# A change to a kernel

A Trainium2 kernel in raw Bass for eight cores. Each change is traced through the code before it is run; then its result is given, and at the end why.

## The inputs

From the reference program:

~~~python
D_MODEL = 2048
BATCH = 1
SEQ = 512
DEPTH = 1
DEC_BATCH = 8
DEC_SEQ = 16
PAST_LEN = 1024
CHUNK = 64
HEAD_DIM = 128
H_FOX = 8
H_BAND = 8
W_FOX = H_FOX * HEAD_DIM
W_BAND = H_BAND * HEAD_DIM
LEFT_CHUNKS = 8
BAND_CHUNKS = LEFT_CHUNKS + 1
BAND_WINDOW = LEFT_CHUNKS * CHUNK
REL_MAX = 128
Q_BLOCK = 128
N_KEYS = 128
N_EXPERTS = N_KEYS * N_KEYS
PEER_HEADS = 8
PEER_TOPK = 16
PEER_QDIM = 256
PEER_HALF = PEER_QDIM // 2
PEER_BLOCK = 128
EPS = 1e-6
FORGET_BIAS = 3.0
ADA_SCALE = 0.5
C_IN = 3 * W_FOX + H_FOX + 3 * W_BAND + 2 * D_MODEL
kernel_name = 'fox_band_peer_adaln_streaming_step'
_drawn_inputs = setup_inputs
def setup_inputs(seed: int = 0) -> dict:
    key = jax.random.key(seed)
    ks = jax.random.split(key, 24)
    nrm = lambda k, shape, s: jax.random.normal(k, shape, jnp.float32) * s
    band_len = min(BAND_WINDOW, PAST_LEN)
    return {
        'x_prompt': nrm(ks[0], (BATCH, SEQ, D_MODEL), 1.0),
        'x_sample': nrm(ks[1], (DEC_BATCH, DEC_SEQ, D_MODEL), 1.0),
        'c_prompt': nrm(ks[2], (BATCH, D_MODEL), 1.0),
        'c_sample': nrm(ks[3], (DEC_BATCH, D_MODEL), 1.0),
        'cache_fox_k': nrm(ks[4], (DEPTH, DEC_BATCH, PAST_LEN, H_FOX, HEAD_DIM), 1.0),
        'cache_fox_v': nrm(ks[5], (DEPTH, DEC_BATCH, PAST_LEN, H_FOX, HEAD_DIM), 1.0),
        'cache_fox_logf': jax.nn.log_sigmoid(FORGET_BIAS + nrm(ks[6], (DEPTH, DEC_BATCH, PAST_LEN, H_FOX), 1.0)),
        'cache_band_k': nrm(ks[7], (DEPTH, DEC_BATCH, band_len, H_BAND, HEAD_DIM), 1.0),
        'cache_band_v': nrm(ks[8], (DEPTH, DEC_BATCH, band_len, H_BAND, HEAD_DIM), 1.0),
        'w_ada': nrm(ks[9], (DEPTH, D_MODEL, 6 * D_MODEL), ADA_SCALE * D_MODEL ** -0.5),
        'b_ada': nrm(ks[10], (DEPTH, 6 * D_MODEL), 0.01),
        'norm_mix': 1.0 + nrm(ks[11], (DEPTH, D_MODEL), 0.01),
        'norm_ffn': 1.0 + nrm(ks[12], (DEPTH, D_MODEL), 0.01),
        'w_in': nrm(ks[13], (DEPTH, D_MODEL, C_IN), D_MODEL ** -0.5),
        'b_forget': FORGET_BIAS + nrm(ks[14], (DEPTH, H_FOX), 0.5),
        'rel_bias': nrm(ks[15], (DEPTH, H_BAND, 2 * REL_MAX + 1), 0.5),
        'w_branch_fox': nrm(ks[16], (DEPTH, W_FOX, D_MODEL), W_FOX ** -0.5),
        'w_branch_band': nrm(ks[17], (DEPTH, W_BAND, D_MODEL), W_BAND ** -0.5),
        'w_out': nrm(ks[18], (DEPTH, D_MODEL, D_MODEL), D_MODEL ** -0.5),
        'w_query': nrm(ks[19], (DEPTH, D_MODEL, PEER_HEADS * PEER_QDIM), D_MODEL ** -0.5),
        'sub_keys': nrm(ks[20], (DEPTH, PEER_HEADS, 2, N_KEYS, PEER_HALF), PEER_HALF ** -0.5),
        'expert_u': nrm(ks[21], (DEPTH, N_EXPERTS, D_MODEL), D_MODEL ** -0.5),
        'expert_v': nrm(ks[22], (DEPTH, N_EXPERTS, D_MODEL), 1.0),
        'norm_final': 1.0 + nrm(ks[23], (D_MODEL,), 0.01),
    }
def setup_inputs(seed=0):
    import zlib
    import numpy as np
    out = dict(_drawn_inputs(seed))
    spreads = {}
    factors = {'cache_fox_logf': 13.344,
     'cache_band_k': 2.686,
     'norm_mix': 5.972,
     'norm_ffn': 11.108,
     'rel_bias': 2.801,
     'norm_final': 33.128}
    for name, (base, spread) in spreads.items():
        noise = np.random.default_rng([zlib.crc32(name.encode()), seed]).standard_normal(out[name].shape)
        drawn = base * np.exp(spread * noise) if base else spread * noise
        out[name] = __import__('jax').numpy.asarray(drawn.astype(out[name].dtype))
    for name, factor in factors.items():
        out[name] = (out[name] * factor).astype(out[name].dtype)
    return out
~~~

## The kernel

This version passes the check below. Parts that the changes do not touch are left out, as marked.

~~~python
from contextlib import ExitStack
import numpy as np
import concourse.bass as bass
from concourse import mybir
F32 = mybir.dt.float32
F32R = mybir.dt.float32r
U32 = mybir.dt.uint32
ALU = mybir.AluOpType
ACT = mybir.ActivationFunctionType
AX = mybir.AxisListType
P = 128
CORES = 8
D = 2048
DC = D // P
# ... lines 15 to 20 left out
H, HD = 8, 128
PAIRS = H // 2
# ... lines 23 to 26 left out
WIDE = 512
NBLK = D // WIDE
# ... lines 29 to 32 left out
NKEY, TOPK = 128, 16
NEXP = NKEY * NKEY
ADA_BLOCKS = 6 * NBLK
ADA_FIRST = 2 * NBLK
ADA_EARLY = ADA_FIRST + 1
ADA_LATE = ADA_BLOCKS - 2
TILE = 1024
KPT = TILE // WIDE
RAW, SPLIT = 8, 3
# ... lines 42 to 44 left out
class Chip:
    def __init__(self, nc, ctx):
        self.nc, self.ctx = nc, ctx
        self.psum = ctx.enter_context(nc.psum_tensor("psum", [P, 8 * WIDE], F32))
# ... lines 49 to 56 left out
    def sem(self, name):
        return self.nc.alloc_semaphore(name=name)
    def bank(self, b, n=1):
        return self.psum[:, b * WIDE:(b + n) * WIDE]
# ... lines 61 to 76 left out
class WeightStream:
    def __init__(self, c, plan):
        self.c, self.plan = c, plan
        self.raw = c.sb("weight_raw", [P, RAW, TILE])
        self.hi = [c.sb(f"weight_hi{s}", [P, TILE], F32R) for s in range(SPLIT)]
        self.lo = [c.sb(f"weight_lo{s}", [P, TILE], F32R) for s in range(SPLIT)]
        self.loaded = [c.sem(f"weight_loaded{s}") for s in range(RAW)]
# ... lines 84 to 98 left out
    def past_splits(self, at, extra):
        left = sum(kind != "whole" for kind, _ in self.plan[:at]) + extra
        for n, (kind, _) in enumerate(self.plan):
            left -= kind != "whole"
            if left < 0:
                return min(n, at + RAW)
        return min(len(self.plan), at + RAW)
    def load(self, sp, until):
        while self.issued < min(until, len(self.plan)):
            n = self.issued
            if n >= RAW:
                before = n - RAW
                kind = self.plan[before][0]
                if kind == "whole":
                    sp.wait_ge(self.whole_used, self.count[before] + 1)
                else:
                    sp.wait_ge(self.divided[kind], self.cut[before] + 1)
            sp.dma_start(self.raw[:, n % RAW], self.plan[n][1]).then_inc(self.loaded[n % RAW], 16)
            self.issued += 1
    def round(self, act, until):
        while self.cut_hi < min(until, len(self.plan)):
# ... lines 120 to 124 left out
            act.wait_ge(self.loaded[n % RAW], 16 * (n // RAW + 1))
            if j >= SPLIT:
                act.wait_ge(self.split_used, j - SPLIT + 1)
            act.activation(self.hi[j % SPLIT][:], self.raw[:, n % RAW], ACT.Copy).then_inc(self.rounded, 1)
    def subtract(self, eng, who, until):
        while self.cut_lo[who] < min(until, len(self.plan)):
# ... lines 131 to 136 left out
            eng.tensor_tensor(self.lo[j % SPLIT][:], self.raw[:, n % RAW], self.hi[j % SPLIT][:].bitcast(F32),
# ... lines 138 to 144 left out
    def next_whole(self, pe):
        n = self.at
        self.at += 1
        pe.wait_ge(self.loaded[n % RAW], 16 * (n // RAW + 1))
        return self.raw[:, n % RAW]
def load_consts(c, inp, names):
    return {n: c.sb(f"const_{n}", list(inp[n].shape)) for n in names}
class Ada:
    def __init__(self, c, ws, k):
        self.c, self.ws, self.k = c, ws, k
        self.cond_act = k["cond"]
        self.rows = [c.sb(f"ada_rows{b}", [P, WIDE]) for b in range(2)]
        self.features = c.sb("ada_features", [P, ADA_FIRST * 4, 2])
        self.staged = c.sb("ada_staged", [OWN, WIDE])
        self.dram = c.nc.dram_tensor("ada_tokens", [ADA_BLOCKS - ADA_FIRST, OWN, WIDE], F32, kind="Internal").ap()
        self.rows_ready, self.cond_ready = c.sem("ada_rows_ready"), c.sem("cond_ready")
        self.stored = c.sem("ada_stored")
    def multiply_tile(self, pe, n, i):
# ... lines 163 to 166 left out
        for kk in range(KPT):
            chunk = i * KPT + kk
            q = chunk % 4
            mm = pe.matmul(bank[q * QUAD:(q + 1) * QUAD, :], self.cond_act[:, chunk, :], w[:, kk * WIDE:(kk + 1) * WIDE],
                           start=(chunk < 4), stop=(chunk >= DC - 4), skip_group_check=True)
        mm.then_inc(self.ws.whole_used, 1)
    def multiply(self, pe, n):
        for i in range(WIDE_TILES):
# ... lines 175 to 194 left out
    def keep(self, dve, n):
# ... lines 196 to 201 left out
        else:
            m = n - ADA_FIRST
            if n >= ADA_LATE:
                dve.tensor_copy(self.late[:, m * WIDE:(m + 1) * WIDE], a[0:OWN, :]).then_inc(c.out_read, 1)
# ... lines 206 to 210 left out
    def store(self, act, n, read):
        m = n - ADA_FIRST
        act.wait_ge(self.c.out_read, read)
        act.dma_start(self.dram[m], self.staged[:]).then_inc(self.stored, 16)
def first_stage(c, inp, ws, ada, k, xm_hi, xm_lo):
    nc = c.nc
    with ExitStack() as tmp:
# ... lines 218 to 222 left out
        small_in = c.sem("small_in")
# ... lines 224 to 227 left out
        first_tiles = ADA_EARLY * WIDE_TILES
        with nc.Block() as block:
            @block.sync
            def _(sp):
                ws.load(sp, RAW)
                for q in range(4):
                    sp.dma_start(x[:, 4 * q:4 * q + 4, :],
                                 inp["x_features"][4 * q:4 * q + 4].rearrange("k p t -> p k t")).then_inc(x_in[q], 16)
                ws.load(sp, first_tiles + RAW)
            @block.scalar
            def _(act):
                for name, buf in k.items():
                    act.dma_start(buf[:], inp[name]).then_inc(small_in, 16)
                act.wait_ge(small_in, 16 * len(k))
# ... lines 242 to 270 left out
            def _(pe):
                pe.wait_ge(small_in, 16 * len(k))
                pe.wait_ge(ada.cond_ready, 1)
                for n in range(ADA_FIRST):
# ... lines 275 to 277 left out
                    if n == NBLK - 1:
# ... lines 279 to 293 left out
            def _(dve):
                dve.wait_ge(small_in, 16 * len(k))
                for n in range(ADA_FIRST):
# ... lines 297 to 299 left out
                    if n == NBLK - 1:
# ... lines 301 to 334 left out
def wide_tile(ws, pe, out, x_hi, x_lo, i, tiles):
    w_hi, w_lo = ws.next_split(pe)
    for kk in range(KPT):
        chunk, at = i * KPT + kk, slice(kk * WIDE, (kk + 1) * WIDE)
        pe.matmul(out, x_hi(chunk), w_hi[:, at], start=(chunk == 0), stop=False, skip_group_check=True)
        pe.matmul(out, x_hi(chunk), w_lo[:, at], start=False, stop=False, skip_group_check=True)
        mm = pe.matmul(out, x_lo(chunk), w_hi[:, at], start=False, stop=(chunk == tiles * KPT - 1), skip_group_check=True)
    mm.then_inc(ws.split_used, 1)
def whole_product(ws, pe, out, x, tiles):
    for i in range(tiles):
        w = ws.next_whole(pe)
        for kk in range(KPT):
            chunk = i * KPT + kk
            mm = pe.matmul(out, x(chunk), w[:, kk * WIDE:(kk + 1) * WIDE], start=(chunk == 0),
                           stop=(chunk == tiles * KPT - 1), skip_group_check=True)
# ... lines 350 to 363 left out
WIDE_TILES = DC // KPT
def second_schedule():
    steps = [("forget",), ("query", 0), ("forget_turn",), ("query", 1), ("forget_sum",), ("query", 2), ("query", 3)]
    ada = [(n, i) for n in range(ADA_EARLY, ADA_LATE) for i in range(WIDE_TILES)]
    gate = [(g, i) for g in range(2 * NBLK) for i in range(WIDE_TILES)]
    turns, stores = [], []
    def some_ada(count):
# ... lines 371 to 376 left out
        for n, i in ada[:count]:
            steps.append(("ada", n, i))
            if i == WIDE_TILES - 1:
                turns.append(n)
        del ada[:count]
    def some_gate(count):
        for g, i in gate[:count]:
            steps.append(("gate", g, i))
            if i == WIDE_TILES - 1:
# ... lines 386 to 408 left out
    last = 2 * PAIRS - 1
    for step in (("scores", last), ("turn_v", last), ("turn", last), ("s_scores", 1), ("values", last), ("s_vrows", 1),
# ... lines 411 to 416 left out
def tiles_of_step(step):
    return {"forget": 2, "query": WIDE_TILES, "kv": 2, "ada": 1, "gate": 1}.get(
        step[0], (8, 4)[step[1]] if step[0] in ("s_scores", "s_values") else 0)
def second_stage(c, inp, ws, ada, k, xm_hi, xm_lo, y_t, gate_rows, proj, logf_out):
# ... lines 421 to 423 left out
    with ExitStack() as tmp:
        sb = lambda name, shape, dt=F32: c.sb(name, shape, dt, tmp)
        q_rows = sb("q_rows", [OWN, 2, WIDE])
# ... lines 427 to 436 left out
        staged = sb("gate_staged", [OWN, WIDE])
# ... lines 438 to 462 left out
        with nc.Block() as block:
            @block.sync
            def _(sp):
                ws.load(sp, ws.mix_from + RAW)
            @block.gpsimd
            def _(pool):
                pool.memset(q_pad[:], 0.0).then_inc(zeroed, 1)
                ws.subtract(pool, "pool", ws.mix_from)
            @block.tensor
            def _(pe):
                kv_slot, probs = {}, {}
                own = lambda buf: lambda i: buf[:, i, 0:OWN]
                for step in steps:
# ... lines 476 to 493 left out
                    elif name == "query":
                        a, _ = c.take_slot(pe)
                        wide_product(ws, pe, a[0:OWN, :], own(xm_hi), own(xm_lo), WIDE_TILES)
# ... lines 497 to 504 left out
                    elif name == "gate":
# ... lines 506 to 508 left out
                        wide_tile(ws, pe, c.bank(7)[0:OWN, :], own(xm_hi), own(xm_lo), i, WIDE_TILES)
                        if i == WIDE_TILES - 1:
# ... lines 511 to 566 left out
                    elif name == "s_scores":
# ... lines 568 to 570 left out
                        pe.wait_ge(ada.rows_ready, ADA_EARLY + sum(s[0] == "ada" for s in steps[:steps.index(step)]) // WIDE_TILES)
# ... lines 572 to 647 left out
            def _(act):
                act.dma_start(past_rows[:, 0:PAST], inp["cache_logf"]).then_inc(past_in, 16)
                act.dma_start(kv[:, 1, :, 0:TP], inp["cum_mask"]).then_inc(cum_in, 16)
                for b in range(2):
                    act.dma_start(bias[:, b, :], inp["band_bias"][b]).then_inc(bias_in[b], 16)
                at = ws.ada_from
                for step in steps:
# ... lines 655 to 669 left out
                    elif name == "scores":
# ... lines 671 to 673 left out
                        if step[1] == PAIRS - 1:
                            act.wait_ge(exped, i + 1)
                            act.dma_start(k["mask"][:], inp["band_mask"]).then_inc(mask_in, 16)
                        elif PAIRS <= step[1] < 2 * PAIRS - 2:
                            b = step[1] % 2
                            act.dma_start(bias[:, b, :], inp["band_bias"][step[1] - PAIRS + 2]).then_inc(bias_in[b], 16)
                        elif step[1] == 2 * PAIRS - 1:
                            act.dma_start(s_bias[:, 0:L[1]], inp["sample_bias"]).then_inc(s_bias_in, 16)
                    elif name == "gate_store":
                        act.wait_ge(gate_read, step[1] + 1)
                        act.dma_start(gate_rows[step[1]], staged[:]).then_inc(gate_stored, 16)
# ... lines 685 to 693 left out
                act.wait_ge(gate_stored, 16 * 2 * NBLK)
# ... lines 695 to 697 left out
            def _(dve):
# ... lines 699 to 710 left out
                for step in steps:
# ... lines 712 to 747 left out
                    elif name == "gate" and step[2] == WIDE_TILES - 1:
# ... lines 749 to 753 left out
                    elif name == "kv":
                        p, m = step[1], step[2]
                        a, b = c.full_slot(dve)
                        if m == 0 and p >= 2:
                            dve.wait_ge(kv_stored[p % 2], 16 * (p // 2))
                        r, h = head(p, m % 2)
                        dve.tensor_copy(new[:, r, m // 2, h, :], a[:, 0:TS])
                        dve.tensor_copy(kv[:, p % 2, m, 0:HALF], a[:, 0:HALF])
                        read(dve.tensor_copy(kv[:, p % 2, m, HALF:T], b[:, 0:HALF]))
                    elif name == "ada" and step[2] == WIDE_TILES - 1:
                        ada.copy(dve, step[1])
                    elif name == "ada_turn":
                        ada.keep(dve, step[1])
                    elif name == "scores":
                        softmax(place[step], c.bank(6), prob[:])
                    elif name == "turn_v":
                        slot = c.full_slot(dve)
                        for a in range(2):
                            op = dve.tensor_copy(v_tok[:, a].rearrange("p t d -> p (t d)"), slot[a])
                        read(op)
                    elif name == "turn":
                        a, _ = c.full_slot(dve)
                        read(dve.tensor_copy(prob_t[:].rearrange("p t q -> p (t q)"), a))
                    elif name == "values":
                        r, h0 = head(step[1], 0)
                        a, _ = c.full_slot(dve)
                        read(dve.tensor_copy(y_t[:, r, h0:h0 + 2, TS:OWN], a[:, 0:2 * CH].rearrange("p (a t) -> p a t", t=CH)))
                    elif name == "s_scores":
                        r = step[1]
                        dve.wait_ge(zeroed, 1)
                        dve.wait_ge(c.out_read, c.emptied)
                        dve.tensor_copy(q_pad[:, :, 0:TS], q_t[:, r * H:(r + 1) * H, 0:TS]).then_inc(pad_ready, 1)
                        softmax(place[step], c.bank(4, 3)[:, 0:L[r]], s_prob[:, 0:L[r]])
                    elif name == "s_vrows":
                        a, b = c.full_slot(dve)
                        dve.tensor_copy(v_rows[:, 0:512], a[0:TS, :])
                        read(dve.tensor_copy(v_rows[:, 512:1024], b[0:TS, :]))
                    elif name == "s_turn":
                        nk = past[step[1]] // P
                        a, b = c.full_slot(dve)
                        op = dve.tensor_copy(s_prob_t[:, 0:4, :].rearrange("p k q -> p (k q)"), a)
                        if nk == 8:
                            op = dve.tensor_copy(s_prob_t[:, 4:8, :].rearrange("p k q -> p (k q)"), b)
                        read(op)
                        a, _ = c.full_slot(dve)
                        read(dve.tensor_copy(s_prob_t[0:TS, nk, :], a[0:TS, 0:P]))
                    elif name == "s_values":
                        a, _ = c.full_slot(dve)
                        read(dve.tensor_copy(o_rows[:], a[:, 0:2 * HD]))
                    elif name == "s_back":
                        a, _ = c.full_slot(dve)
                        pairs_of = y_t[:, step[1], :, 0:TS].rearrange("p (g r) i -> p g r i", r=2)
                        for odd in range(2):
                            turned = a[:, odd * P:(odd + 1) * P].rearrange("p (g r i) -> p g r i", r=2, i=TS)
                            op = dve.tensor_copy(pairs_of[:, :, odd], turned[:, :, odd])
                        read(op)
def third_stage(c, inp, ws, ada, k, y_t, gate_rows, x_own, idx_t, gate_t, x_norm, ada_rows):
    nc = c.nc
    with ExitStack() as tmp:
        sb = lambda name, shape, dt=F32: c.sb(name, shape, dt, tmp)
        mixed = sb("mixed", [P, DC, OWN])
        merged = sb("merged", [OWN, D])
        square = sb("square", [OWN, D])
        part = square[:, 0:2 * WIDE].rearrange("t (b n) -> t b n", n=WIDE)
        gain = sb("gain_rows", [OWN, D])
        col = sb("norm_cols", [OWN, 3 + NBLK])
        q_rows = merged[:, 0:2 * WIDE].rearrange("t (b n) -> t b n", n=WIDE)
        q_t = sb("peer_q_t", [P, 2, 4, OWN])
        keys = sb("sub_keys", [P, 2 * H, NKEY])
        top = sb("top_keys", [OWN, H, 2, TOPK])
        top_at = sb("top_keys_at", [OWN, H, 2, TOPK], U32)
        top_atf = sb("top_keys_atf", [OWN, H, 2, TOPK])
        cand = square[:].rearrange("t (h a b) -> t h a b", h=H, a=TOPK)
        best = sb("best", [OWN, H, TOPK])
        best_at = sb("best_at", [OWN, H, TOPK], U32)
        rank_at = sb("rank_at", [OWN, 2, H, TOPK], U32)
        rank = sb("rank", [OWN, 2, H, TOPK])
        found = sb("found", [OWN, 3, H * TOPK])
        chosen = found[:].rearrange("t s (h a) -> t s h a", a=TOPK)
        most = sb("best_of_all", [OWN, H, 1])
# ... lines 834 to 840 stand in the diff
        def query_slot(eng, n, which):
            u = first_query + 3 * n + which
            eng.wait_ge(*c.full_at[u])
            return c.slot(u)[0]
        ada.late = ada_rows
# ... lines 846 to 860 stand in the diff
                for g in range(2 * NBLK):
                    a, _ = c.take_slot(pe)
                    r = g // NBLK
                    whole_product(ws, pe, a[0:OWN, :], lambda i: y_t[:, r, i, :], H // KPT)
                def turn_own(src, blocks_ready=None):
                    for half in range(2):
                        slot = c.take_slot(pe)
                        if blocks_ready:
                            pe.wait_ge(blocks_ready, (half + 1) * NBLK // 2)
                        for i in range(8):
                            mm = pe.transpose(slot[i // 4][:, (i % 4) * OWN:(i % 4 + 1) * OWN],
                                              src[:, (half * 8 + i) * P:(half * 8 + i + 1) * P], k["ident"][0:OWN, 0:OWN])
                        mm.then_inc(c.out_ready, 1)
                        c.count_fill()
                pe.wait_ge(c.out_read, c.filled)
                turn_own(merged)
                pe.wait_ge(c.out_read, c.filled)
                for n in range(NBLK):
                    a, _ = c.take_slot(pe)
# ... lines 880 to 886 stand in the diff
                    filled = c.filled
                    a, _ = c.take_slot(pe)
                    pe.wait_ge(c.out_read, filled)
                    for i in range(4):
                        mm = pe.transpose(a[:, i * OWN:(i + 1) * OWN], q_rows[:, n % 2, i * P:(i + 1) * P], k["ident"][0:OWN, 0:OWN])
                    mm.then_inc(c.out_ready, 1)
                    c.count_fill()
                    filled = c.filled
                    a, _ = c.take_slot(pe)
                    pe.wait_ge(c.out_read, filled)
                    for i in range(4):
                        mm = pe.matmul(a[0:OWN, i * P:(i + 1) * P], q_t[:, n % 2, i, :], keys[:, 4 * n + i, :], start=True, stop=True)
                    mm.then_inc(c.out_ready, 1)
                    c.count_fill()
                for n in range(ADA_LATE, ADA_BLOCKS):
                    ada.multiply(pe, n)
                pe.wait_ge(sem["found"], 1)
                a, _ = c.take_slot(pe)
                pe.transpose(a[:, 0:OWN], found[:, 0, :], k["ident"][0:OWN, 0:OWN]).then_inc(c.out_ready, 1)
                c.count_fill()
                pe.wait_ge(sem["found"], 2)
                a, _ = c.take_slot(pe)
                pe.transpose(a[:, 0:OWN], found[:, 2, :], k["ident"][0:OWN, 0:OWN]).then_inc(c.out_ready, 1)
                c.count_fill()
                for n in range(ADA_LATE, ADA_BLOCKS):
# ... lines 912 to 919 stand in the diff
                    act.activation(sig[:, 1, n * WIDE:(n + 1) * WIDE], x_own[:, n * WIDE:(n + 1) * WIDE], ACT.Square,
                                   accum_out=col[:, 3 + n:4 + n]).then_inc(sem["squares"], 1)
                act.wait_ge(sem["xn"], 1)
                act.activation(col[:, 1:2], col[:, 1:2], ACT.Sqrt).then_inc(sem["root"], 1)
                def exp_best(n):
                    act.wait_ge(sem["shifted"], n + 1)
                    act.activation(best[:, 2 * n:2 * n + 2], best[:, 2 * n:2 * n + 2], ACT.Exp).then_inc(sem["exp"], 1)
                for n in range(NBLK):
                    a = query_slot(act, n, 0)
                    act.activation(q_rows[:, n % 2, :], a[0:OWN, :], ACT.Copy).then_inc(c.out_read, 1)
                    a = query_slot(act, n, 1)
                    act.activation(q_t[:, n % 2], a[:, 0:4 * OWN].rearrange("p (i t) -> p i t", t=OWN),
                                   ACT.Copy).then_inc(c.out_read, 1)
                    a = query_slot(act, n, 2)
                    act.activation(score[:, 4 * n:4 * n + 4, :], a[0:OWN, :].rearrange("t (m k) -> t m k", k=NKEY),
                                   ACT.Copy).then_inc(c.out_read, 1)
                    if n:
                        exp_best(n - 1)
                exp_best(NBLK - 1)
            @block.vector
            def _(dve):
                def read(op):
                    op.then_inc(c.out_read, 1)
                def keep_turned():
                    for half in range(2):
                        slot = c.full_slot(dve)
                        for j in range(2):
                            at = slice(half * 8 + j * 4, half * 8 + j * 4 + 4)
                            op = dve.tensor_copy(mixed[:, at, :], slot[j][:, 0:4 * OWN].rearrange("p (i t) -> p i t", t=OWN))
                        read(op)
                for g in range(2 * NBLK):
                    r, at = g // NBLK, slice(g % NBLK * WIDE, (g % NBLK + 1) * WIDE)
                    a, _ = c.full_slot(dve)
                    dve.wait_ge(sem["gated"], r + 1)
                    if r == 0:
                        read(dve.tensor_tensor(merged[:, at], a[0:OWN, :], sig[:, r, at], ALU.mult))
                    else:
                        dve.tensor_tensor(part[:, g % 2], a[0:OWN, :], sig[:, r, at], ALU.mult).then_inc(sem["scaled"], 1)
# ... lines 958 to 965 stand in the diff
                    read(dve.tensor_tensor(part[:, n % 2], a[0:OWN, :], ada_rows[:, at], ALU.mult))
                    dve.wait_ge(c.out_read, c.emptied)
                    dve.tensor_tensor(x_own[:, at], x_own[:, at], part[:, n % 2], ALU.add).then_inc(sem["x2"], 1)
                scale_at = slice(2 * D, 3 * D)
                dve.scalar_tensor_tensor(out=gain[:], in0=ada_rows[:, scale_at], scalar=1.0, in1=gain[:],
                                         op0=ALU.add, op1=ALU.mult).then_inc(sem["scaled"], 1)
                dve.wait_ge(sem["squares"], NBLK)
                dve.tensor_reduce(col[:, 0:1], col[:, 3:3 + NBLK], AX.X, ALU.add).then_inc(sem["scaled"], 1)
                dve.wait_ge(sem["scaled"], NBLK + 2)
                dve.tensor_scalar(col[:, 1:2], col[:, 0:1], 1.0 / D, EPS, ALU.mult, ALU.add).then_inc(sem["xn"], 1)
                dve.wait_ge(sem["root"], 1)
                dve.reciprocal(col[:, 2:3], col[:, 1:2]).then_inc(sem["xn"], 1)
                dve.wait_ge(sem["xn"], 2)
                for first in range(0, NBLK, 2):
                    blocks = [slice(n * WIDE, (n + 1) * WIDE) for n in (first, first + 1)]
                    for at in blocks:
                        dve.scalar_tensor_tensor(out=x_norm[:, at], in0=x_own[:, at], scalar=col[:, 2:3], in1=gain[:, at],
                                                 op0=ALU.mult, op1=ALU.mult).then_inc(sem["xn"], 1)
                    for j, at in enumerate(blocks):
                        dve.wait_ge(sem["xn"], 2 + first + j + 1)
                        dve.tensor_tensor(x_norm[:, at], x_norm[:, at], ada_rows[:, D + at.start:D + at.stop],
                                          ALU.add).then_inc(sem["modulated"], 1)
                keep_turned()
                done = [0]
                def after(op):
                    op.then_inc(sem["step"], 1)
                    done[0] += 1
                    dve.wait_ge(sem["step"], done[0])
                def retrieve(n):
                    heads = range(2 * n, 2 * n + 2)
                    hs = slice(2 * n, 2 * n + 2)
                    lists = [(h, s) for h in heads for s in range(2)]
                    for h, s in lists:
                        op = dve.max(top[:, h, s, 0:8], score[:, 2 * h + s, :])
                    after(op)
                    for h, s in lists:
                        dve.max_index(top_at[:, h, s, 0:8], top[:, h, s, 0:8], score[:, 2 * h + s, :])
                        op = dve.match_replace(rest[:, 2 * h + s, :], top[:, h, s, 0:8], score[:, 2 * h + s, :], LOWEST)
                    after(op)
                    for h, s in lists:
                        op = dve.max(top[:, h, s, 8:16], rest[:, 2 * h + s, :])
                    after(op)
                    for h, s in lists:
                        op = dve.max_index(top_at[:, h, s, 8:16], top[:, h, s, 8:16], rest[:, 2 * h + s, :])
                    after(op)
                    grid = [OWN, 2, TOPK, TOPK]
                    dve.tensor_copy(top_atf[:, hs], top_at[:, hs])
                    after(dve.tensor_tensor(cand[:, hs], top[:, hs, 0, :].unsqueeze(3).broadcast_to(grid),
                                            top[:, hs, 1, :].unsqueeze(2).broadcast_to(grid), ALU.add))
                    flat = cand.rearrange("t h a b -> t h (a b)")
                    crest = rest.rearrange("t (h c) n -> t h (c n)", c=2)
                    for h in heads:
                        op = dve.max(best[:, h, 0:8], flat[:, h, :])
                    after(op)
                    for h in heads:
                        dve.max_index(best_at[:, h, 0:8], best[:, h, 0:8], flat[:, h, :])
                        op = dve.match_replace(crest[:, h, :], best[:, h, 0:8], flat[:, h, :], LOWEST)
                    after(op)
                    for h in heads:
                        op = dve.max(best[:, h, 8:16], crest[:, h, :])
                    after(op)
                    for h in heads:
                        op = dve.max_index(best_at[:, h, 8:16], best[:, h, 8:16], crest[:, h, :])
                    dve.tensor_copy(most[:, hs, :], best[:, hs, 0:1])
                    after(op)
                    dve.tensor_scalar(rank_at[:, 0, hs], best_at[:, hs], 4, None, ALU.logical_shift_right)
                    after(dve.tensor_scalar(rank_at[:, 1, hs], best_at[:, hs], TOPK - 1, None, ALU.bitwise_and))
                    dve.tensor_tensor(best[:, hs], best[:, hs], most[:, hs, :].broadcast_to([OWN, 2, TOPK]),
                                      ALU.subtract).then_inc(sem["shifted"], 1)
                    after(dve.tensor_copy(rank[:, :, hs], rank_at[:, :, hs]))
                    for s in range(2):
                        after(dve.tensor_tensor(cand[:, hs], k["iota"][0:OWN, :].unsqueeze(1).unsqueeze(1).broadcast_to(grid),
                                                rank[:, s, hs].unsqueeze(3).broadcast_to(grid), ALU.is_equal))
                        after(dve.tensor_tensor(cand[:, hs], cand[:, hs], top_atf[:, hs, s, :].unsqueeze(2).broadcast_to(grid),
                                                ALU.mult))
                        after(dve.tensor_reduce(chosen[:, s, hs, :], cand[:, hs], AX.X, ALU.add))
                for n in range(NBLK):
                    c.emptied = first_query + 3 * (n + 1)
                    dve.wait_ge(c.out_read, c.emptied)
                    retrieve(n)
                dve.scalar_tensor_tensor(out=found[:, 0, :], in0=found[:, 0, :], scalar=float(NKEY), in1=found[:, 1, :],
                                         op0=ALU.mult, op1=ALU.add).then_inc(sem["found"], 1)
                dve.wait_ge(sem["exp"], NBLK)
# ... lines 1049 to 1060 left out
def expert_stage(c, inp, ws, ada_rows, k, x_own, idx_t, gate_t, x_norm, y_out):
    nc = c.nc
    with ExitStack() as tmp:
# ... lines 1064 to 1072 left out
        col = sb("final_cols", [OWN, 3 + NBLK])
# ... lines 1074 to 1078 left out
        with nc.Block() as block:
            @block.sync
            def _(sp):
                sp.dma_start(gain, inp["norm_final"].broadcast_to([OWN, D])).then_inc(gain_in, 16)
                for i, half in enumerate((slice(0, D // 2), slice(D // 2, D))):
                    sp.wait_ge(done, 4 + i)
                    sp.dma_start(y_out[:, half], x_norm[:, half]).then_inc(stored, 16)
                sp.wait_ge(stored, 32)
            @block.gpsimd
            def _(pool):
                for buf in (x_hi, x_lo):
                    pool.memset(buf[:].bitcast(F32), 0.0).then_inc(cleared, 1)
                for i in range(2 * OWN):
# ... lines 1092 to 1097 left out
                    table = inp["expert_u"] if i < OWN else inp["expert_v"]
# ... lines 1099 to 1103 left out
            def _(pe):
                pe.wait_ge(x_split, 2)
                for t in range(OWN):
# ... lines 1107 to 1110 left out
                    for n in range(NBLK):
                        out, at = c.bank(4 * (t % 2) + n), slice(n * WIDE, (n + 1) * WIDE)
# ... lines 1113 to 1117 left out
                for t in range(OWN):
# ... lines 1119 to 1121 left out
                    for n in range(NBLK):
                        mm = pe.matmul(c.bank(n)[g * QUAD:(g + 1) * QUAD, :], wide_w[:, t, :],
                                       rows[:, i % RING, n * WIDE:(n + 1) * WIDE], start=(t < GROUPS),
                                       stop=(t >= OWN - GROUPS), skip_group_check=True)
                    mm.then_inc(summed, 1)
                for n in range(NBLK):
                    pe.wait_ge(copied, n + 1)
                    pe.matmul(c.bank(4 + n)[0:OWN, :], k["ungroup"][:], sums[:, n * WIDE:(n + 1) * WIDE], start=True,
                              stop=True).then_inc(joined, 1)
            @block.scalar
            def _(act):
# ... lines 1133 to 1140 left out
                for n in range(NBLK):
                    act.wait_ge(added, n + 1)
                    at = slice(n * WIDE, (n + 1) * WIDE)
                    act.activation(square[:, at], x_own[:, at], ACT.Square, accum_out=col[:, 3 + n:4 + n]).then_inc(square_done, 1)
# ... lines 1145 to 1147 left out
            def _(dve):
# ... lines 1149 to 1167 left out
                blocks = [slice(n * WIDE, (n + 1) * WIDE) for n in range(NBLK)]
                for n, at in enumerate(blocks):
                    dve.tensor_copy(sums[:, at], c.bank(n)).then_inc(copied, 1)
                for n, at in enumerate(blocks):
                    dve.wait_ge(joined, n + 1)
                    dve.tensor_tensor(square[:, at], c.bank(4 + n)[0:OWN, :], ada_rows[:, 3 * D + n * WIDE:3 * D + (n + 1) * WIDE],
                                      ALU.mult).then_inc(copied, 1)
                    dve.wait_ge(copied, NBLK + n + 1)
                    dve.tensor_tensor(x_own[:, at], x_own[:, at], square[:, at], ALU.add).then_inc(added, 1)
                dve.wait_ge(square_done, NBLK)
                dve.tensor_reduce(col[:, 0:1], col[:, 3:3 + NBLK], AX.X, ALU.add).then_inc(done, 1)
# ... lines 1179 to 1184 left out
                for half in (slice(0, D // 2), slice(D // 2, D)):
                    dve.scalar_tensor_tensor(out=x_norm[:, half], in0=x_own[:, half], scalar=col[:, 2:3], in1=gain[:, half],
# ... lines 1187 to 1189 left out
def build(nc, inp, proj, logf, y_out):
    with ExitStack() as ctx:
        c = Chip(nc, ctx)
        plan = [("whole", inp["w_ada"][i]) for i in range(ADA_EARLY * WIDE_TILES)]
        counts = {"ada": ADA_EARLY * WIDE_TILES}
# ... lines 1195 to 1197 left out
        last_tile = {n: (n + 1) * WIDE_TILES - 1 for n in range(ADA_EARLY)}
        whole = ADA_EARLY * WIDE_TILES
        for step in second_schedule():
# ... lines 1201 to 1203 left out
            if step[0] in ("s_scores", "s_values"):
                tiles = inp[("fox", "band")[step[1]] + ("_k" if step[0] == "s_scores" else "_v")]
# ... lines 1206 to 1210 left out
            plan += [(kind, inp[array][at + i]) for i in range(n)]
# ... lines 1212 to 1215 left out
        mix_from = len(plan)
        for array in ("w_branch", "w_out", "w_peer_query"):
            plan += [("whole", inp[array][i]) for i in range(inp[array].shape[0])]
            whole += inp[array].shape[0]
        for n in range(ADA_LATE, ADA_BLOCKS):
            plan += [("whole", inp["w_ada"][n * WIDE_TILES + i]) for i in range(WIDE_TILES)]
            whole += WIDE_TILES
            last_tile[n] = whole - 1
        k = load_consts(c, inp, CONSTS)
        ws = WeightStream(c, plan)
        ws.ada_from, ws.mix_from = ada_from, mix_from
        ada = Ada(c, ws, k)
        ada.last_tile, ada.turned_slot = last_tile, {}
        gate_rows = nc.dram_tensor("gate_rows", [2 * NBLK, OWN, WIDE], F32, kind="Internal").ap()
        y_t = c.sb("mixer_out", [P, 2, H, OWN])
        with ExitStack() as tokens:
            xm_hi, xm_lo = (c.sb(f"xm_{n}", [P, DC, T], F32R, tokens) for n in ("hi", "lo"))
            first_stage(c, inp, ws, ada, k, xm_hi, xm_lo)
            second_stage(c, inp, ws, ada, k, xm_hi, xm_lo, y_t, gate_rows, proj, logf)
        x_own, x_norm = c.sb("x_own", [OWN, D]), c.sb("x_norm", [OWN, D])
        ada_rows = c.sb("ada_rows", [OWN, (ADA_BLOCKS - ADA_FIRST) * WIDE])
        idx_t, gate_t = c.sb("expert_index", [P, OWN], U32), c.sb("expert_gate", [P, OWN])
        third_stage(c, inp, ws, ada, k, y_t, gate_rows, x_own, idx_t, gate_t, x_norm, ada_rows)
        expert_stage(c, inp, ws, ada_rows, k, x_own, idx_t, gate_t, x_norm, y_out)
def wide_tiles(w):
    d, n = w.shape
    return np.ascontiguousarray(w.reshape(d // P // KPT, KPT, P, n // WIDE, WIDE).transpose(3, 0, 2, 1, 4)).reshape(-1, P, TILE)
# ... lines 1243 to 1246 left out
def shared_layout(a):
# ... lines 1248 to 1276 left out
    return {
        "w_ada": wide_tiles(a["w_ada"][0]),
        "b_first": feature_major(b_ada[:2 * D]), "b_late": np.ascontiguousarray(b_ada[2 * D:].reshape(-1, WIDE)),
# ... lines 1280 to 1287 left out
        "sub_keys": np.ascontiguousarray(a["sub_keys"][0].reshape(2 * H, NKEY, P).transpose(2, 0, 1)),
# ... lines 1289 to 1294 left out
def core_layout(a, core):
# ... lines 1296 to 1310 left out
    return {
        **caches,
        "x_features": np.ascontiguousarray(x.T.reshape(DC, P, T)),
        "x_own": np.ascontiguousarray(x[:OWN]),
# ... lines 1315 to 1320 left out
def kernel(**inputs):
# ... lines 1322 to 1327 left out
    inp = {n[3:]: nc.dram_tensor(n, v.shape, mybir.dt.from_np(v.dtype), kind="ExternalInput").ap()
# ... lines 1329 to 1332 left out
    build(nc, inp, proj, logf, y_out)
# ... lines 1334 to 1343 left out
~~~

## The check

Each version is built for the chip and then run in the instruction-level simulator with its race detector on. The run must end, and the outputs must be finite and agree with the reference within bounds. A version can fail by a data race, a semaphore race, a deadlock, NaN or inf, wrong values, a read of memory that it has not written, or a refusal by the build. The simulator fills memory that was never written with NaN and refuses most reads of bytes that still belong to an earlier tile.

## Change 1, to the kernel above

~~~diff
--- before.py
+++ after.py
@@ -834,7 +834,7 @@
         total = sb("gate_total", [OWN, 2, H])
         sig = sb("gate_sigmoid", [OWN, 2, D])
         score, rest = (sig[:, s, :].rearrange("t (m n) -> t m n", n=NKEY) for s in range(2))
-        small_in, gates_in, ada_in = c.sem("third_in"), c.sem("gates_in"), c.sem("ada_in")
+        small_in, keys_in, gates_in, ada_in = c.sem("third_in"), c.sem("sub_keys_in"), [c.sem(f"gates_in{r}") for r in range(2)], c.sem("ada_in")
         sem = {n: c.sem(f"third_{n}") for n in ("gated", "scaled", "x2", "squares", "root", "xn", "modulated", "shifted", "step", "exp", "found")}
         end = len(ws.plan)
         first_query = c.emptied + 2 * NBLK + 2 + NBLK + 2
@@ -846,15 +846,21 @@
         with nc.Block() as block:
             @block.sync
             def _(sp):
+                branch, out = ws.mix_from + 2 * NBLK * H // KPT, ws.mix_from + 2 * NBLK * H // KPT + NBLK * WIDE_TILES
                 for r in range(2):
                     sp.dma_start(sig[:, r, :].rearrange("t (n c) -> t n c", c=WIDE),
-                                 gate_rows[r * NBLK:(r + 1) * NBLK].rearrange("n t c -> t n c")).then_inc(gates_in, 16)
-                sp.dma_start(x_own[:], inp["x_own"]).then_inc(small_in, 16)
+                                 gate_rows[r * NBLK:(r + 1) * NBLK].rearrange("n t c -> t n c")).then_inc(gates_in[r], 16)
+                ws.load(sp, branch)
                 early = ADA_LATE - ADA_FIRST
-                sp.dma_start(ada_rows[:, 0:early * WIDE].rearrange("t (n c) -> t n c", c=WIDE),
-                             ada.dram[0:early].rearrange("n t c -> t n c")).then_inc(ada_in, 16)
+                for first, last in ((0, NBLK), (NBLK, early)):
+                    sp.dma_start(ada_rows[:, first * WIDE:last * WIDE].rearrange("t (n c) -> t n c", c=WIDE),
+                                 ada.dram[first:last].rearrange("n t c -> t n c")).then_inc(ada_in, 16)
+                    if first == 0:
+                        sp.dma_start(x_own[:], inp["x_own"]).then_inc(small_in, 16)
+                        ws.load(sp, branch + RAW)
                 sp.dma_start(gain[:], inp["norm_ffn"].broadcast_to([OWN, D])).then_inc(small_in, 16)
-                sp.dma_start(keys[:], inp["sub_keys"]).then_inc(small_in, 16)
+                ws.load(sp, out)
+                sp.dma_start(keys[:], inp["sub_keys"]).then_inc(keys_in, 16)
                 ws.load(sp, end)
             @block.tensor
             def _(pe):
@@ -880,7 +886,7 @@
                     whole_product(ws, pe, a[0:OWN, :], lambda i: mixed[:, i, :], WIDE_TILES)
                 turn_own(x_norm, sem["modulated"])
                 pe.wait_ge(c.out_read, c.filled)
-                pe.wait_ge(small_in, 48)
+                pe.wait_ge(keys_in, 16)
                 for n in range(NBLK):
                     a, _ = c.take_slot(pe)
                     whole_product(ws, pe, a[0:OWN, :], lambda i: mixed[:, i, :], WIDE_TILES)
@@ -912,8 +918,8 @@
                     ada.turn(pe, n)
             @block.scalar
             def _(act):
-                act.wait_ge(gates_in, 32)
                 for r in range(2):
+                    act.wait_ge(gates_in[r], 16)
                     act.activation(sig[:, r, :], sig[:, r, :], ACT.Sigmoid).then_inc(sem["gated"], 1)
                 for n in range(NBLK):
                     act.wait_ge(sem["x2"], n + 1)
@@ -958,8 +964,8 @@
                         dve.wait_ge(sem["scaled"], g % NBLK + 1)
                         read(dve.tensor_tensor(merged[:, at], merged[:, at], part[:, g % 2], ALU.add))
                 keep_turned()
-                dve.wait_ge(small_in, 48)
-                dve.wait_ge(ada_in, 16)
+                dve.wait_ge(small_in, 32)
+                dve.wait_ge(ada_in, 32)
                 for n in range(NBLK):
                     at = slice(n * WIDE, (n + 1) * WIDE)
                     a, _ = c.full_slot(dve)
~~~

### Trace

**Step 1. The diff, hunk by hunk.**
- Hunk 1: `gates_in` becomes a list of two semaphores, `gates_in0` and `gates_in1`; `keys_in` is new (`sub_keys_in`); `small_in` and `ada_in` stay.
- Hunk 2 (sync queue): `gates_in[r]` per half of `sig`; `ws.load(sp, branch)` after the gates; the `ada_rows` load is cut in two, both on `ada_in`; `x_own` moves between them, with `ws.load(sp, branch + RAW)` behind it; then `gain`, `ws.load(sp, out)`, `keys` on `keys_in`, and `ws.load(sp, end)`.
- Hunk 3 (tensor): `small_in` 48 becomes `keys_in` 16.
- Hunk 4 (scalar): one wait per half on `gates_in[r]`.
- Hunk 5 (vector): `small_in` 32 and `ada_in` 32.

**Step 2. Names and totals of the semaphores.**
Does each wait equal the full count of its semaphore? `gates_in[0]` gets one DMA, 16, and the wait is 16. `gates_in[1]` is the same. `keys_in` gets one DMA and a wait of 16. `small_in` now gets `x_own` and `gain`, 32 in all, and `dve.wait_ge(small_in, 32)` asks for all of it. `ada_in` gets two DMAs, 32, and the wait is 32.
The Trainium skill, in the page on DMA bandwidth and descriptors, warns that two DMAs sharing a semaphore can meet an intermediate threshold with mixed partial completions. Neither shared semaphore has an intermediate wait in the printed lines, so only full landing satisfies them. Lines 1049 to 1060 are left out and could hold another use; nothing printed points to one.

**Step 3. Arithmetic of `branch` and `out`.**
`2 * NBLK * H // KPT` is evaluated left to right: 2·4 = 8, times 8 = 64, // 2 = 32. So `branch` = `mix_from` + 32. The consumer loop is `for g in range(2 * NBLK)` with `whole_product(..., H // KPT)`, that is 8 calls of 4 tiles, 32. `NBLK * WIDE_TILES` = 4·8 = 32, so `out` = `mix_from` + 64, which matches the four `w_out` calls of 8 tiles. Both limits fall exactly at phase edges.

**Step 4. Can the sync queue block itself at `ws.load(sp, branch)`?**
The second stage ended with `ws.load(sp, ws.mix_from + RAW)`, so relative tiles 0..7 are issued. The first new one is relative 8: `before` = 0, a "whole" tile, waiting on `whole_used` for tile 0. A middle trip, relative 20, waits for tile 12 (g = 3's first tile). The last, relative 31, waits for tile 23, the last tile of g = 5.
What does tensor need to finish g = 5? Tiles up to 23, issued in order before relative 31 and each needing only a tile eight earlier; free slots, which vector empties; and `y_t`, already on chip. Vector needs `sem["gated"]` at 1 for g 0..3 and 2 for g 4..7. Scalar gives these after `gates_in[0]` and `gates_in[1]`, whose DMAs stand ahead of this load on the queue. Vector's first `small_in` wait comes only after all eight g and `keep_turned()`. No edge leads back to a DMA behind the load.

**Step 5. `ws.load(sp, branch + RAW)`.**
It issues relative 32..39, waiting for tiles 24..31, the last being g = 7's last tile. `ada_rows[0:2048]` and `x_own` are already issued. Tensor needs tiles 24..31, all issued in step 4, and slots that vector drains under `gated` 2. Still nothing from `gain` or the second `ada_in` part. That closes the most suspicious order: vector's `ada_in` 32 wait follows branch work, and the remaining DMAs need only branch tiles consumed.

**Step 6. `gain`, then `ws.load(sp, out)`.**
Relative 40..63 are issued here. Relative 40 waits for tile 32, the first tile of w_out n = 0; relative 63 waits for tile 55, the last tile of n = 2. Tensor reaches w_out after `turn_own(merged)` and `pe.wait_ge(c.out_read, c.filled)`, which vector's `keep_turned()` answers before its `small_in` wait. For later blocks, vector must drain slots, which needs `small_in` 32 and `ada_in` 32: the four DMAs (`x_own`, `gain`, two `ada_rows` parts) all precede this load. The chain proceeds.

**Step 7. `keys` late.**
`keys` is issued once tile 55 is released. Tensor's `pe.wait_ge(keys_in, 16)` stands after `turn_own(x_norm, sem["modulated"])` and before the query products. Modulation depends on `x_own`, `gain`, `ada_rows`, scalar's squares and the four w_out blocks; tiles 56..63 were issued before `keys`. Tensor therefore stops at most for the transfer. Its first read of `keys` is `keys[:, 4 * n + i, :]` after the wait. `ws.load(sp, end)` then issues relative 64 after tile 56, as the ring demands.

**Step 8. Does removing tensor's `small_in` wait expose a read?**
Tensor reads `merged`, `mixed`, `x_norm`, `q_rows`, `q_t`, `found`, `keys` and consts; `x_own` and `gain` are read by vector and, for Square, `x_own` by scalar. Scalar's Square reads `x_own` only after `sem["x2"]`, which vector raises after its `small_in` wait. Only `keys` needed tensor's wait, and it has its own.

**Step 9. The split sigmoid.**
With r = 0, scalar waits `gates_in[0]` 16 and rewrites `sig[:, 0, :]`. The other DMA may still be writing `sig[:, 1, :]`, bytes D..2D of the row in elements, disjoint. With r = 1 the wait is on its own semaphore. Vector's `gated` r + 1 is ordered by scalar's completions. The later Square output into `sig[:, 1, ...]` waits for `x2`, raised by vector after it has used the gates.

**Step 10. The halves of `ada_rows`.**
`early` = 22 − 8 = 14. Parts are (0, 4) and (4, 14): columns 0..2047 and 2048..7167, matching `ada.dram[0:4]` and `[4:14]`. Shapes are [OWN, 4, 512] and [OWN, 10, 512] on both sides. `ada.keep` writes `self.late` at m = 14 and 15, columns 7168..8191, so no overlap. The DRAM reads only move later; the wait on `ada.stored` is in left-out lines and is not altered here.

**Step 11. Operands and space.**
No buffer is added; the DMAs are DRAM to SBUF from the sync queue with unchanged dtype. Two semaphores more are allocated; the total is not printed, but the visible use is below the 256 on the core, of which some are reserved.

**Step 12. Weighing.**
No fault follows from the printed lines. The riskiest new ordering is vector's `ada_in` 32 and `small_in` 32 behind two blocking weight loads; it is closed because `ws.load(sp, branch + RAW)` waits only for branch tiles, which vector drains before those waits. The forecast is that the version passes, the remaining doubt lying in unseen lines.

Verdict before the run: it passes the check (chance of passing: 94 in 100).

### Result

The version passed the check. It also gave the right result on a Trainium2 chip.

## Why change 1 passed

A near version failed with a semaphore race:

~~~text
SemaphoreRace: Activation (I-8212) waits for semaphore $156 gates_in >= 16, which can be met by SP (I-7534) (incremented it to 16) and also by SP (I-7535) (incremented it to 32): on hardware the wait may pass after either.
~~~

From that version to this one:

~~~diff
--- before.py
+++ after.py
@@ -835,5 +835,5 @@
         sig = sb("gate_sigmoid", [OWN, 2, D])
         score, rest = (sig[:, s, :].rearrange("t (m n) -> t m n", n=NKEY) for s in range(2))
-        small_in, keys_in, gates_in, ada_in = c.sem("third_in"), c.sem("sub_keys_in"), c.sem("gates_in"), c.sem("ada_in")
+        small_in, keys_in, gates_in, ada_in = c.sem("third_in"), c.sem("sub_keys_in"), [c.sem(f"gates_in{r}") for r in range(2)], c.sem("ada_in")
         sem = {n: c.sem(f"third_{n}") for n in ("gated", "scaled", "x2", "squares", "root", "xn", "modulated", "shifted", "step", "exp", "found")}
         end = len(ws.plan)
@@ -850,6 +850,6 @@
                 for r in range(2):
                     sp.dma_start(sig[:, r, :].rearrange("t (n c) -> t n c", c=WIDE),
-                                 gate_rows[r * NBLK:(r + 1) * NBLK].rearrange("n t c -> t n c")).then_inc(gates_in, 16)
-                    ws.load(sp, ws.mix_from + (RAW, branch - ws.mix_from)[r])
+                                 gate_rows[r * NBLK:(r + 1) * NBLK].rearrange("n t c -> t n c")).then_inc(gates_in[r], 16)
+                ws.load(sp, branch)
                 early = ADA_LATE - ADA_FIRST
                 for first, last in ((0, NBLK), (NBLK, early)):
@@ -920,5 +920,5 @@
             def _(act):
                 for r in range(2):
-                    act.wait_ge(gates_in, 16 * (r + 1))
+                    act.wait_ge(gates_in[r], 16)
                     act.activation(sig[:, r, :], sig[:, r, :], ACT.Sigmoid).then_inc(sem["gated"], 1)
                 for n in range(NBLK):
~~~

The easiest place to break was the split sigmoid. Scalar now starts on `sig[:, 0, :]` when only the first gate DMA must have landed. `act.wait_ge(gates_in[r], 16)` stays sound because `gates_in[r]` receives exactly one increment of 16, so each wait asks for a full count.

The near version put both DMAs on a single `gates_in` and waited for `16 * (r + 1)`. Its r = 0 `ws.load` had the limit `ws.mix_from + RAW`, which the second stage had already reached, so no load or wait separated the two DMAs. The message names these two gate loads, the only DMAs in the printed lines that raise `gates_in`: SP (I-7534) brings the count to 16 and SP (I-7535) to 32, and Activation (I-8212) may pass on either. The rule is in the message, and the Trainium skill's page on DMA bandwidth and descriptors gives the mechanism: engines finish independently, so part of the second DMA can fill the first one's count. The unchanged kernel was safe with one semaphore because it waited for the whole 32 before either half.

The new weight loads do not deadlock: `ws.load(sp, branch + RAW)` waits only for branch tiles, which are consumed before vector waits on `small_in` or `ada_in`, and `ws.load(sp, out)` stands behind every DMA that those two waits need.

The trace in hindsight. The forecast was right. Step 2 decided the semaphore side: every wait equals the full total of its semaphore (16, 16, 16, 32, 32), and step 9 applied this to the split sigmoid. Steps 3 to 7 settled the blocking loads; their tile numbers recount correctly (32, 64, then tiles 23, 31 and 55 as the last waited for). Step 8's list of tensor reads omits `y_t`, the weight tiles and `ada.rows`, which do not depend on the removed wait. Step 2 on other uses of the semaphores, step 10 on `ada.stored` and step 11 on the semaphore total rested on left-out lines; the pass settles these doubts for the simulator, and the chip gave the right result.

To carry over. When one wait for the total of several DMAs on a semaphore is split into staged waits, check that each stage has its own semaphore, or that each increment a stage's wait does not count is ordered after that wait or after the increments it counts. For weight loads moved ahead of other DMAs on the same queue, check that the tiles they wait for can be consumed without those later DMAs.
